# A change to a kernel

A Trainium2 kernel in raw Bass. Each change is traced through the code before it is run; then its result is given, and at the end why.

## The inputs

From the reference program:

~~~python
D_MODEL = 1024
BATCH = 1
SEQ = 256
DEPTH = 2
ATTN_HEAD_DIM = 64
ATTN_HEADS = D_MODEL // (2 * ATTN_HEAD_DIM)
ATTN_WIDTH = ATTN_HEADS * 2 * ATTN_HEAD_DIM
Q_BLOCK = 128
NUM_BUCKETS = 32
MAX_EXACT = NUM_BUCKETS // 2
MAX_DISTANCE = 128
SSD_D_INNER = 2 * D_MODEL
SSD_HEAD_DIM = 64
SSD_HEADS = SSD_D_INNER // SSD_HEAD_DIM
SSD_GROUPS = 4
SSD_D_STATE = 128
SSD_CONV = 4
SSD_CHUNK = 128
SSD_CONV_DIM = SSD_D_INNER + 2 * SSD_GROUPS * SSD_D_STATE
SSD_IN_DIM = 2 * SSD_D_INNER + 2 * SSD_GROUPS * SSD_D_STATE + SSD_HEADS
FFN_DIM = D_MODEL * 7 // 2
N_EXPERTS = 8
TOP_K = 2
NORM_EPS = 1e-6
kernel_name = "hybrid_diffattn_ssd_moe"
_drawn_inputs = setup_inputs
def setup_inputs(seed: int = 0) -> dict:
    key = jax.random.key(seed)
    ks = iter(jax.random.split(key, 40))
    n_even = (DEPTH + 1) // 2
    n_odd = DEPTH // 2
    def nrm(shape, scale):
        return jax.random.normal(next(ks), shape, jnp.float32) * scale
    def gain(shape):
        return 1.0 + nrm(shape, 0.02)
    dt0 = jnp.exp(jax.random.uniform(next(ks), (n_odd, SSD_HEADS), jnp.float32)
                  * (math.log(0.1) - math.log(0.001)) + math.log(0.001))
    dt_bias = dt0 + jnp.log(-jnp.expm1(-dt0))
    a_log = jnp.log(jax.random.uniform(next(ks), (n_odd, SSD_HEADS), jnp.float32, minval=1.0, maxval=16.0))
    return {
        "x": nrm((BATCH, SEQ, D_MODEL), 1.0),
        "rel_bias": nrm((NUM_BUCKETS, ATTN_HEADS), 0.5),
        "norm_mix": gain((DEPTH, D_MODEL)),
        "norm_ffn": gain((DEPTH, D_MODEL)),
        "attn_w_in": nrm((n_even, D_MODEL, 3 * ATTN_WIDTH), D_MODEL ** -0.5),
        "attn_q_gain": gain((n_even, ATTN_HEAD_DIM)),
        "attn_k_gain": gain((n_even, ATTN_HEAD_DIM)),
        "attn_lambda": nrm((n_even, 4, ATTN_HEAD_DIM), 0.1),
        "attn_subln": gain((n_even, 2 * ATTN_HEAD_DIM)),
        "attn_w_out": nrm((n_even, ATTN_WIDTH, D_MODEL), ATTN_WIDTH ** -0.5),
        "ffn_w_gate": nrm((n_even, D_MODEL, FFN_DIM), D_MODEL ** -0.5),
        "ffn_w_up": nrm((n_even, D_MODEL, FFN_DIM), D_MODEL ** -0.5),
        "ffn_w_down": nrm((n_even, FFN_DIM, D_MODEL), FFN_DIM ** -0.5),
        "ssd_w_in": nrm((n_odd, D_MODEL, SSD_IN_DIM), D_MODEL ** -0.5),
        "ssd_conv_w": nrm((n_odd, SSD_CONV, SSD_CONV_DIM), SSD_CONV ** -0.5),
        "ssd_conv_b": nrm((n_odd, SSD_CONV_DIM), 0.02),
        "ssd_dt_bias": dt_bias,
        "ssd_a_log": a_log,
        "ssd_d": gain((n_odd, SSD_HEADS)),
        "ssd_norm": gain((n_odd, SSD_D_INNER)),
        "ssd_w_out": nrm((n_odd, SSD_D_INNER, D_MODEL), SSD_D_INNER ** -0.5),
        "moe_router": nrm((n_odd, D_MODEL, N_EXPERTS), D_MODEL ** -0.5),
        "moe_w_gate": nrm((n_odd, N_EXPERTS, D_MODEL, FFN_DIM), D_MODEL ** -0.5),
        "moe_w_up": nrm((n_odd, N_EXPERTS, D_MODEL, FFN_DIM), D_MODEL ** -0.5),
        "moe_w_down": nrm((n_odd, N_EXPERTS, FFN_DIM, D_MODEL), FFN_DIM ** -0.5),
    }
def setup_inputs(seed=0):
    import zlib
    import numpy as np
    out = dict(_drawn_inputs(seed))
    spreads = {}
    factors = {}
    for name, (base, spread) in spreads.items():
        noise = np.random.default_rng([zlib.crc32(name.encode()), seed]).standard_normal(out[name].shape)
        drawn = base * np.exp(spread * noise) if base else spread * noise
        out[name] = __import__('jax').numpy.asarray(drawn.astype(out[name].dtype))
    for name, factor in factors.items():
        out[name] = (out[name] * factor).astype(out[name].dtype)
    return out
~~~

## The kernel

This version passes the check below. Parts that the changes do not touch are left out, as marked.

~~~python
import math
from contextlib import ExitStack
import numpy as np
import concourse.bass as bass
from concourse import mybir
F32 = mybir.dt.float32
F32R = mybir.dt.float32r
I32 = mybir.dt.int32
ALU = mybir.AluOpType
ACT = mybir.ActivationFunctionType
AX_X = mybir.AxisListType.X
P = 128
D = 1024
KD = D // P
T = 256
TT = T // P
HEADS = 8
HD = 64
# ... lines 19 to 21 left out
GROUPS = 4
NSTATE = 128
SH = 32
HPG = SH // GROUPS
E = 8
SLOTS = 96
# ... lines 28 to 36 left out
QUARTER = 1024
SLOT = 4096
# ... lines 39 to 45 stand in the diff
NCONST = _at
NORM_MIX, NORM_FFN, CONV_B, SSD_NORM, SUBLN, Q_GAIN, K_GAIN = 0, 16, 32, 56, 72, 73, 74
ROWS_B = 75
NDIST = 2 * P + P - 1
def constants():
    c = np.zeros((P, NCONST), np.float32)
    i = np.arange(P)
    def put(name, v):
        a, b = CONSTS[name]
        c[:, a:b] = v
    put("ident", np.eye(P))
    put("anti", np.eye(P)[::-1])
    put("mean_d", 1.0 / D)
    put("mean_hd", (i[:, None] // HD == i[None, :] // HD) / HD)
# ... lines 60 to 65 stand in the diff
    put("rank_of", (E - np.arange(E))[None, :])
    put("eps", EPS)
# ... lines 68 to 84 left out
class Chain:
    def __init__(self, eng, sem):
        self.eng, self.sem, self.n = eng, sem, 0
    def link(self, ins):
        self.n += 1
        ins.then_inc(self.sem, 1)
        self.eng.wait_ge(self.sem, self.n)
class Banks:
# ... lines 93 to 95 left out
        self.at = {}
    def plan(self, name, bank, tile=None):
        self.at[name] = (bank, self.count[bank], self.fulls[bank], tile)
        self.count[bank] += 1
        self.fulls[bank] += tile is None
    def claim(self, pe, name):
        b, k = self.at[name][:2]
        if k:
            pe.wait_ge(self.free[b], k)
    def finish(self, ins, name):
        assert self.at[name][3] is None
        ins.then_inc(self.full[self.at[name][0]], 1)
    def ready(self, eng, name):
        b, _, k, tile = self.at[name]
        if tile:
            self.tile_end(eng, tile)
        else:
            eng.wait_ge(self.full[b], k + 1)
    def release(self, ins, name):
        ins.then_inc(self.free[self.at[name][0]], 1)
    def released(self, eng, name):
        b, k = self.at[name][:2]
        eng.wait_ge(self.free[b], k + 1)
# ... lines 119 to 154 left out
def hybrid_trunk(nc, x, rel_bias, norm_mix, norm_ffn, attn_w_in, attn_q_gain, attn_k_gain, attn_lambda,
# ... lines 156 to 165 left out
    with ExitStack() as ctx:
        def sb(name, shape, dt=F32):
            return ctx.enter_context(nc.sbuf_tensor(name, shape, dt))
        def sem(name):
            return ctx.enter_context(nc.semaphore(name))
        cst = sb("cst", [P, NCONST])
# ... lines 172 to 175 left out
        small = sb("small", [P, 64])
# ... lines 177 to 182 left out
        def act_parts(at, *shape):
            names = " ".join("abcd"[:len(shape)])
# ... lines 185 to 190 stand in the diff
        ehidT_full = act_parts(4096, 2, 2, 4, P)
        hTg, ehidT = hTg_full[:, :, :, 0:SLOTS], ehidT_full[:, :, :, :, 0:SLOTS]
        HEAD = KD * T
        SLOT_AT = 3 * HEAD
# ... lines 195 to 201 left out
        def carve(spec, region, at, end):
            got = []
            for shape in spec:
                n = int(np.prod(shape))
                v = region[:, at:at + n]
                if len(shape) > 1:
                    names = " ".join("abc"[:len(shape)])
                    v = v.rearrange(f"p ({names}) -> p {names}", **{"abc"[i]: s for i, s in enumerate(shape)})
                got.append(v)
                at += n
            assert at <= end, (at, end)
            return got
        LAYER = (mem, HEAD, SLOT_AT + 3 * SLOT)
        qT, kT, V, oT, bias, A, L, lam_in, st, sqb, rq = carve(
            [(HEADS, T), (HEADS, T), (TT, D), (HEADS, T), (HEADS, T), (2, 384), (2, 2 * 384), (4 * HD,), (2, 16),
# ... lines 217 to 225 stand in the diff
        AT = slot_mem(3)[:, 0:HEADS * 384].rearrange("p (h n) -> p h n", h=HEADS)
        onehot, ubias = tables[0:BUCKETS + 1, 0:NDIST], tables[0:HEADS, 384:384 + NDIST]
# ... lines 228 to 254 left out
        def C(name, n=P):
            a, b = CONSTS[name]
            return cst[0:n, a:b]
        bank = [ctx.enter_context(nc.psum_tensor(f"bank{b}", [P, 512], F32)) for b in range(8)]
# ... lines 259 to 261 left out
        w_used = sem("w_used")
        def dense_tile_end(eng, tile):
            eng.wait_ge(w_used, 4 * DENSE[tile] + 4)
        B = Banks(full, free, dense_tile_end)
        DENSE_NORM = {("attn_out", 1): 1, ("ffn_down", NC_F - 1): 2}
        CONV_TILES = [("ssd_b", 0), ("ssd_c", 0)] + [("ssd_x", t) for t in range(4)]
        CORE_AT = {("ssd_x", 3): 0, ("ssd_z", 0): 1, ("ssd_z", 1): 2, ("ssd_z", 2): 3}
# ... lines 269 to 273 left out
        for at in range(28):
# ... lines 275 to 299 left out
        for b in range(4):
            B.plan(("ffn_acc", b), b, ("ffn_down", NC_F - 1) if b == 3 else None)
# ... lines 302 to 321 stand in the diff
        XNAT_BANK = {0: 5, 2: 6, 1: 7, 3: 0}
        B.plan("logits", 4)
# ... lines 324 to 375 left out
        h_ready = sem("h_ready")
        qk_sq, qk_rstd = sem("qk_sq"), sem("qk_rstd")
# ... lines 378 to 389 stand in the diff
        list_ready, this_ready = sem("list_ready"), sem("this_ready")
# ... lines 391 to 427 left out
        def _(sp):
            sp.dma_start(xin[:, :, :], x[0].rearrange("(a p) n -> p a n", p=P)).then_inc(in_x, 16)
            for q in range(4):
                sp.dma_start(quarter(view("attn_q", DENSE_SLOT[0]), q), quarter(SOURCE["attn_q"](0), q))\
                    .then_inc(in_first[q], 16)
                if q == 1:
                    sp.dma_start(cst[:, P:NCONST], const[:, P:NCONST]).then_inc(in_const, 16)
            for src, part, r0, c0 in (
# ... lines 436 to 443 left out
                sp.dma_start(rows[r0:r0 + n, part, c0:c0 + wd], src).then_inc(in_rows, 16)
            sp.dma_start(small[0:SH, 16:17], ssd_d[0].rearrange("(n a) -> n a", a=1)).then_inc(in_misc, 16)
            sp.dma_start(relb[0:BUCKETS, :], rel_bias).then_inc(in_misc, 16)
            sp.dma_start(onehot[:, :], hot).then_inc(in_misc, 16)
            sp.dma_start(lam_in, attn_lambda.rearrange("o a d -> o (a d)").broadcast_to([P, 4 * HD])).then_inc(in_lam, 16)
# ... lines 449 to 455 left out
            def job_tiles(e, job, first):
                for m, (kind, c) in enumerate(ET):
# ... lines 458 to 462 left out
                    elif slot < 3:
                        sp.wait_ge(y_ready, GROUPS)
# ... lines 465 to 477 left out
        def _(pool):
# ... lines 479 to 486 left out
            pool.dma_start(alog[:, 0, :], ssd_a_log[0:1, :].broadcast_to([P, SH])).then_inc(in_dt, 16)
            pool.dma_start(alog[:, 1, :], ssd_dt_bias[0:1, :].broadcast_to([P, SH])).then_inc(in_dt, 16)
# ... lines 489 to 497 left out
            for c in range(NC_F):
                for hf in range(2):
                    pool.wait_ge(gate_silu_done, 2 * c + hf + 1)
# ... lines 501 to 521 stand in the diff
            pool.wait_ge(token_rate, 1)
            pool.dma_start(gain_row, norm_ffn[1:2, :].broadcast_to([P, D])).then_inc(in_gain_row, 16)
# ... lines 524 to 557 left out
        def _(pe):
            def mm(o, lhsT, rhs, start, stop, shared=False):
                return nc.tensor.matmul(o, lhsT, rhs, start=start, stop=stop, skip_group_check=shared)
# ... lines 561 to 570 left out
            ones = sqT.rearrange("p k t -> p (k t)")
# ... lines 572 to 576 left out
            B.finish(nc.tensor.transpose(bank[2][:, 0:16], rows[0:16, 1, :], cst[0:16, 0:16]), "mix")
# ... lines 578 to 598 left out
            def project(tile, banks, q, fresh=None):
                if fresh and q == 0:
                    keep_busy(banks[0], 2)
                if fresh == 0 and q == 0:
                    keep_busy(banks[0], 3, 512, xin[:, 0, :])
                if fresh is not None:
                    pe.wait_ge(h_lo, 4 * fresh + q + 1)
                for j in range(2):
                    w = parts(tile, q, j)
                    k = 2 * q + j
                    for m in range(4):
                        last = three(bank[banks[m // 2]][:, (m % 2) * T:(m % 2 + 1) * T],
                                     [p[:, m * P:(m + 1) * P] for p in w], [h2[:, part, k, :] for part in range(2)],
                                     k == 0 and m % 2 == 0, k == KD - 1 and m % 2 == 1)
                last.then_inc(w_used, 1)
# ... lines 614 to 727 left out
            def step_products():
# ... lines 729 to 732 left out
                for tt in range(TT):
                    for k in range(KD):
                        last = mm(bank[1][:, tt * P:(tt + 1) * P], xT[:, k, tt * P:(tt + 1) * P],
                                  wdt[:, k, :].unsqueeze(1).broadcast_to([P, P // SH, SH]), k == 0, k == KD - 1)
                B.finish(last, "dt")
# ... lines 738 to 746 stand in the diff
                    B.claim(pe, ("xn", g, c))
                    for b in range(4):
                        last = nc.tensor.transpose(bank[B.at["xn", g, c][0]][:, b * P:(b + 1) * P],
                                                   xsT[:, 4 * g + b, c * P:(c + 1) * P], C("ident"))
# ... lines 751 to 760 stand in the diff
                    B.claim(pe, ("conv", 2 * t + hf))
                for q in range(4):
# ... lines 763 to 768 left out
                    project(tile, banks, q, 2 if t == 0 else None)
            for tile, g in CORE_AT.items():
# ... lines 771 to 815 stand in the diff
                        B.claim(pe, ("y_ms", g + 1))
# ... lines 817 to 946 left out
        def _(act):
# ... lines 948 to 951 left out
            def logs_and_exps():
                nc.scalar.preload_act_table_set("natural_log_exp_and_others")
# ... lines 954 to 993 left out
            def attention(at):
# ... lines 995 to 1003 left out
                if at in QK_MEAN_AT:
                    for hf in range(2):
# ... lines 1006 to 1011 left out
                        fn(rq[:, hf, :], rq[:, hf, :], ACT.Exp, scale=-0.5).then_inc(qk_rstd, 1)
# ... lines 1013 to 1016 left out
                if at in SCORES_AT:
                    h = SCORES_AT[at]
                    act.wait_ge(logit_ready, h + 1)
                    for m in range(2):
                        for qb in range(2):
                            a, n = m * 384 + qb * P, P + qb * P
                            j = 2 * m + qb
                            last = fn(L[:, h % 2, a:a + n], L[:, h % 2, a:a + n], ACT.Exp,
                                      bias=st[:, h % 2, 4 + j:5 + j], accum_out=st[:, h % 2, 8 + j:9 + j])
                    last.then_inc(p_ready, 1)
                if at in VALUES_AT:
                    b = VALUES_AT[at]
                    B.ready(act, ("o", b))
                    fn(qT[:, 2 * b:2 * b + 2, :], bank[VALUES_BANK[b]][:, :], ACT.Square).then_inc(o_sq, 1)
# ... lines 1031 to 1035 left out
                if at in O_MEAN_AT:
# ... lines 1037 to 1040 left out
                    fn(qT[:, 2 * b:2 * b + 2, :], qT[:, 2 * b:2 * b + 2, :], ACT.Exp, scale=-0.5).then_inc(o_rstd, 1)
            def silu_gate(c):
                for hf in range(2):
                    B.released(act, ("g", c, hf))
                    fn(sg[:, 2 * (c % 2) + hf, :], sg[:, 2 * (c % 2) + hf, :], ACT.Silu).then_inc(gate_silu_done, 1)
# ... lines 1046 to 1051 left out
            def conv_first_tap(t, halves):
                for i in halves:
                    B.released(act, ("conv", i))
                    if i >= 2:
                        act.wait_ge(conv_out, i - 1)
                    for j in range(2):
                        blk = conv_block(i) + j
                        last = fn(cvb[:, i % 2, j * T:(j + 1) * T], xr[:, i % 4, j * T:(j + 1) * T], ACT.Identity,
                                  bias=colB[:, CONV_B + blk:CONV_B + blk + 1], scale=colA[:, 72 + blk:73 + blk])
                    last.then_inc(conv_first, 1)
            def conv_silu(k):
                act.wait_ge(taps_done, k + 1)
                dest = BT if k < 2 else CT if k < 4 else xsT
                at = 2 * k - (0 if k < 2 else 4 if k < 4 else 8)
                fn(dest[:, at:at + 2, :], cvb[:, k % 2, :], ACT.Silu).then_inc(conv_out, 1)
            def ssd_decays():
                act.wait_ge(in_dt, 48)
                fn(alog[:, 0, :], alog[:, 0, :], ACT.Exp).then_inc(a_exp, 1)
# ... lines 1070 to 1091 stand in the diff
                        B.released(act, ("z", g, hf))
                    fn(zr[:, 4 * g:4 * g + 4, :], zr[:, 4 * g:4 * g + 4, :], ACT.Silu).then_inc(z_silu, 1)
            def gated_squares(groups):
                for g in groups:
                    act.wait_ge(gated, g + 1)
                    fn(zr[:, 4 * g:4 * g + 4, :], xsT[:, 4 * g:4 * g + 4, :], ACT.Square).then_inc(y_sq, 1)
            def y_rms(g):
# ... lines 1099 to 1105 stand in the diff
                act.wait_ge(y_ready, g + 1)
                if g in (1, 2):
                    dense_tile_end(act, ("ssd_z", 3))
# ... lines 1109 to 1125 left out
            for n, (kind, t) in enumerate(DT):
# ... lines 1127 to 1139 left out
                if before == ("ffn_gate", 1):
                    hidden_hi(0)
# ... lines 1142 to 1162 stand in the diff
                    logs_and_exps()
                if before == ("ssd_z", 2):
# ... lines 1165 to 1179 left out
                    squares(1)
                if before == ("ffn_down", NC_F - 1):
# ... lines 1182 to 1187 stand in the diff
                    gated_squares([2])
                    nc.scalar.preload_act_table(ACT.Silu)
# ... lines 1190 to 1208 left out
                    silu_gate(0)
                if (kind, t) == ("ssd_c", 0):
# ... lines 1211 to 1216 stand in the diff
                if n == 0:
                    act.wait_ge(lam_dot, 2)
                    fn(small[:, 22:24], small[:, 20:22], ACT.Exp).then_inc(lam_exp, 1)
                if (kind, t) == ("ffn_down", NC_F - 2):
# ... lines 1221 to 1235 stand in the diff
                    gated_squares([3])
                    logs_and_exps()
            def router_turns():
# ... lines 1239 to 1248 left out
                fn(cj[:, :, JOBS + 1], squared, ACT.Exp, scale=-0.5).then_inc(token_rate, 1)
            def gathered_first():
                for half in range(2):
                    gather_ready(act, half, 0)
                    for q in range(4):
                        d = 4 * half + q
                        last = fn(hTg[:, 0, d, :], bank[1 + 2 * half][:, q * SLOTS:(q + 1) * SLOTS], ACT.Identity,
                                  scale=colB[:, NORM_FFN + KD + d:NORM_FFN + KD + d + 1])
                    last.then_inc(hg_hi, 1)
            def second_weight():
                act.wait_ge(top_diff, 1)
                fn(tw[:, 1, 0:TT], tw[:, 0, 0:TT], ACT.Exp).then_inc(top_exp, 1)
# ... lines 1261 to 1267 left out
            def copy_result(job, halves=(0, 1)):
# ... lines 1269 to 1271 left out
                for half in halves:
                    fn(ynat[0:SLOTS, half * 512:(half + 1) * 512], bank[4 + half][0:SLOTS, :], ACT.Identity,
                       scale=this_weight).then_inc(y_ready_e, 1)
            def job_body(job, first=False):
# ... lines 1276 to 1294 left out
                def hidden_hi(c):
                    job_ready(act, ("hidT", c), job)
                    nc.scalar.copy(ehidT[:, c % 2, 0, :, :], bank[6][:, 0:4 * SLOTS].rearrange("p (k n) -> p k n", k=4)).then_inc(hid_hi, 1)
# ... lines 1298 to 1323 left out
        def _(dve):
# ... lines 1325 to 1421 left out
            def attention(at):
# ... lines 1423 to 1442 left out
                if at in RAW_SCALE_AT:
                    t = RAW_SCALE_AT[at]
                    dve.wait_ge(rstd_ready, 1)
                    for hf in range(2):
# ... lines 1447 to 1449 left out
                        src = two(bank[2 * (t % 2) + hf][:, :])
                        rate = rstd[:, 0:T].unsqueeze(1).broadcast_to([P, 2, T])
                        if t % 2 == 0:
                            src, rate = (v.rearrange("p a (b t) -> p a b t", b=TT) for v in (src, rate))
# ... lines 1454 to 1462 left out
                if at in O_SCALE_AT:
# ... lines 1464 to 1469 left out
                    tt_(place[:, 1], oT[:, pair, :], place[:, 0].bitcast(F32), ALU.subtract).then_inc(o_lo, 1)
# ... lines 1471 to 1486 left out
            def step_sizes():
# ... lines 1488 to 1495 left out
                stt(out=dta[:, :, :], in0=dtv[:, :, :], scalar=-1.0, in1=dtv[:, :, :], op0=ALU.mult,
                    op1=ALU.max).then_inc(sp_abs, 1)
            def decays():
# ... lines 1499 to 1513 stand in the diff
                if i >= 4:
                    dve.wait_ge(taps_done, i - 3)
                B.release(per_token(two(xr[:, i % 4, :]), two(bank[B.at["conv", i][0]][:, :])), ("conv", i))
            def conv_taps(i):
                dve.wait_ge(conv_first, i + 1)
                for tap in range(3):
                    sh = 3 - tap
                    for j in range(2):
                        blk = conv_block(i) + j
                        o = cvb[:, i % 2, j * T + sh:(j + 1) * T]
                        last = stt(out=o, in0=xr[:, i % 4, j * T:(j + 1) * T - sh],
                                   scalar=colA[:, 24 * tap + blk:24 * tap + blk + 1], in1=o, op0=ALU.mult, op1=ALU.add)
                    if tap < 2:
                        link(last)
                last.then_inc(taps_done, 1)
            def core_inputs(g):
                for c in range(TT):
# ... lines 1531 to 1533 left out
                    B.release(tt_(xd[:, g % 2, c * 512:(c + 1) * 512].rearrange("p (h d) -> p h d", d=HD),
                                  bank[B.at["xn", g, c][0]][:, :].rearrange("p (h d) -> p h d", d=HD),
                                  dtv[:, c, g * HPG:(g + 1) * HPG].unsqueeze(2).broadcast_to([P, HPG, HD]), ALU.mult),
# ... lines 1537 to 1570 stand in the diff
                    for j in range(2):
                        blk = 4 * g + 2 * half + j
                        last = stt(out=xsT[:, blk, :], in0=xsT[:, blk, :], scalar=dcol[:, blk:blk + 1],
                                   in1=bank[1 + half][:, j * T:(j + 1) * T], op0=ALU.mult, op1=ALU.add)
                    B.release(last, ("y", g, half))
# ... lines 1576 to 1587 left out
            def sum_gated(groups):
                for g in groups:
                    dve.wait_ge(y_sq, g + 1)
                    link(tt_(zr[:, 4 * g:4 * g + 2, :], zr[:, 4 * g:4 * g + 2, :], zr[:, 4 * g + 2:4 * g + 4, :], ALU.add))
                    tt_(zr[:, 4 * g, :], zr[:, 4 * g, :], zr[:, 4 * g + 1, :], ALU.add).then_inc(y_sum, 1)
# ... lines 1593 to 1611 left out
            for n, (kind, t) in enumerate(DT):
# ... lines 1613 to 1638 left out
                if before[0] == "ffn_down" and before[1] < NC_F - 2:
# ... lines 1640 to 1647 stand in the diff
                    conv_scale(2 * i + 1)
                if (kind, t) in CORE_AT:
# ... lines 1650 to 1655 stand in the diff
                    raw_lo(DENSE_NORM[before], 2)
# ... lines 1657 to 1660 left out
                if n == 0:
                    raw_lo(0, 3)
# ... lines 1663 to 1674 stand in the diff
                    ssd_norm(2)
# ... lines 1676 to 1699 left out
                if (kind, t) == ("ssd_c", 0):
                    conv_scale(0)
# ... lines 1702 to 1707 stand in the diff
                if n in SPLIT_LAST:
# ... lines 1709 to 1717 left out
                if (kind, t) == ("ssd_c", 0):
                    decays()
                    conv_taps(1)
# ... lines 1721 to 1731 stand in the diff
                    conv_taps(10)
                if before == ("ssd_z", 1):
# ... lines 1734 to 1738 left out
            def first_lo(q):
# ... lines 1740 to 1743 left out
                tt_(lo, quarter(w, q), hi.bitcast(F32), ALU.subtract).then_inc(w_lo, 1)
# ... lines 1745 to 1767 left out
            ts_(oh[:, 2, :], above, 2.0, None, ALU.is_lt).then_inc(sel_ready, 1)
# ... lines 1769 to 1792 left out
            def pass_places():
# ... lines 1794 to 1796 left out
                V_.tensor_copy(flag[:, 1:2], flag[:, 0:1]).then_inc(flag_ready, 1)
# ... lines 1798 to 1960 left out
~~~

## The check

Each version is built for the chip and then run in the instruction-level simulator with its race detector on. The run must end, and the outputs must be finite and agree with the reference within bounds. A version can fail by a data race, a semaphore race, a deadlock, NaN or inf, wrong values, a read of memory that it has not written, or a refusal by the build. The simulator fills memory that was never written with NaN and refuses most reads of bytes that still belong to an earlier tile.

## Change 1, to the kernel above

~~~diff
--- before.py
+++ after.py
@@ -39,7 +39,7 @@
 CONSTS = {}
 _at = 0
 for _name, _n in (("ident", 128), ("anti", 128), ("mean_d", 128), ("mean_hd", 128), ("mean_v", 128),
-                  ("mean_g", 128), ("upto", 128), ("before", 128), ("ones", 128), ("slot_no", SLOTS),
+                  ("mean_g", 128), ("before", 128), ("upto", 128), ("ones", 128), ("upto_again", 128), ("slot_no", SLOTS),
                   ("rank_of", E), ("eps", 1), ("one", 1), ("odd_even", 128), ("pair_of", 16), ("token", 2)):
     CONSTS[_name] = (_at, _at + _n)
     _at += _n
@@ -60,6 +60,7 @@
     put("mean_v", 1.0 / P)
     put("mean_g", 1.0 / (DI // GROUPS))
     put("upto", i[:, None] <= i[None, :])
+    put("upto_again", i[:, None] <= i[None, :])
     put("before", i[:, None] < i[None, :])
     put("ones", 1.0)
     put("slot_no", np.arange(SLOTS)[None, :])
@@ -185,6 +186,8 @@
             at += SPLITS * 2 * QUARTER
             return split_mem[:, at:at + int(np.prod(shape))].rearrange(
                 f"p ({names}) -> p {names}", **{"abcd"[i]: n for i, n in enumerate(shape)})
+        spread_mem = sb("spread_mem", [2 * SH, T + SH], F32R)
+        acsT, pick = spread_mem[:, 0:T], spread_mem[:, T:T + SH]
         h2 = act_parts(0, 2, KD, T)
         in2 = [act_parts(at, 2, 4, T) for at in (4096, 0, 2048)]
         hTg_full = act_parts(2048, 2, KD, P)
@@ -217,9 +220,9 @@
              (2, 512), (2, 512)], *LAYER)
         hid, sg = carve([(2, 4 * T), (4, 512)], *LAYER)
         hid = hid.rearrange("p b (f t) -> p b f t", f=4)
-        (xsT, BT, CT, xd, xw, Bn, cbm, stS, dec, eC, cvb, wdt, dtv, dta, da, acs, w0, alog, rg) = carve(
-            [(16, T), (4, T), (4, T), (2, 2 * 512), (2, 512), (2, P), (2, 2 * P), (2, 512), (4, 512), (2, 512),
-             (2, 512), (KD, SH), (TT, SH), (TT, SH), (TT, SH), (TT, SH), (SH,), (2, SH), (2, T)], *LAYER)
+        (xsT, BT, CT, xd, cbm, mix, cvb, wdt, dtv, dta, da, acs, alog, rg) = carve(
+            [(16, T), (4, T), (4, T), (2, 2 * 512), (2, T + P), (HPG, T + P), (2, 512), (KD, SH), (TT, SH), (TT, SH),
+             (TT, 2 * SH), (TT, SH), (2, SH), (2, T)], *LAYER)
         zr = slot_mem(3).rearrange("p (b t) -> p b t", b=16)
         xr = slot_mem(3)[:, 2048:4096].rearrange("p (b n) -> p b n", b=4)
         xin = slot_mem(3)[:, 0:TT * D].rearrange("p (a b) -> p a b", a=TT)
@@ -302,20 +305,25 @@
         B.plan(("ms", 2), 0), B.plan("dt", 1), B.plan("acs", 2)
         for i in range(10):
             B.plan(("conv", i), 4 + i % 4, CONV_TILES[i // 2])
+        CORE_BANKS = [(0, 3), (4, 5), (0, 3), (4, 5)]
         for g in range(GROUPS):
-            B.plan(("xn", g, 0), 7), B.plan(("cb", g), 6), B.plan(("xn", g, 1), 4 if g else 1)
+            B.plan(("xn", g, 0), 7), B.plan(("cb", g), 6), B.plan(("xn", g, 1), 1)
+            for hf in range(2):
+                if g:
+                    B.plan(("z", g - 1, hf), CORE_BANKS[g][hf], ("ssd_z", g - 1))
+                else:
+                    B.plan(("conv", 10 + hf), CORE_BANKS[g][hf], CONV_TILES[5])
             if g:
-                B.plan(("z", g - 1, 0), 0, ("ssd_z", g - 1)), B.plan(("z", g - 1, 1), 3, ("ssd_z", g - 1))
-            else:
-                B.plan(("conv", 10), 0, CONV_TILES[5]), B.plan(("conv", 11), 3, CONV_TILES[5])
-            B.plan(("state", g), 1)
+                for half in range(2):
+                    B.plan(("y", g - 1, half), 1 + half)
             for half in range(2):
-                for c in range(TT):
-                    B.plan(("ab", g, half, c), 4 + 2 * half + c)
-            for half in range(2):
-                B.plan(("y", g, half), 1 + half)
+                for i in range(2):
+                    B.plan(("ab", g, half, i), 7 - i)
+        B.plan(("y_ms", 0), 0)
         B.plan(("z", 3, 0), 6, ("ssd_z", 3)), B.plan(("z", 3, 1), 7, ("ssd_z", 3))
-        for g in range(GROUPS):
+        for half in range(2):
+            B.plan(("y", 3, half), 1 + half)
+        for g in range(1, GROUPS):
             B.plan(("y_ms", g), 4 + g)
         for b in range(4):
             B.plan(("ssd_acc", b), b, ("ssd_out", 3) if b == 3 else None)
@@ -378,12 +386,10 @@
         lam_dot, lam_exp, lam_ready = sem("lam_dot"), sem("lam_exp"), sem("lam_ready")
         logit_ready, p_ready, attn_ready = sem("logit_ready"), sem("p_ready"), sem("attn_ready")
         o_sq, o_rstd, o_ready, o_hi, o_lo = sem("o_sq"), sem("o_rstd"), sem("o_ready"), sem("o_hi"), sem("o_lo")
-        sp_abs, sp_ln, a_exp, da_ready, w0_arg, w0_ready = (sem(n) for n in (
-            "sp_abs", "sp_ln", "a_exp", "da_ready", "w0_arg", "w0_ready"))
+        sp_abs, sp_ln, a_exp, da_ready, acs_hi = (sem(n) for n in (
+            "sp_abs", "sp_ln", "a_exp", "da_ready", "acs_hi"))
         conv_first, conv_out = sem("conv_first"), sem("conv_out")
-        xw_ready, arg1_ready, dec_ready, m_ready, ce_ready = (sem(n) for n in (
-            "xw_ready", "arg1_ready", "dec_ready", "m_ready", "ce_ready"))
-        cbm_ready = sem("cbm_ready")
+        dec_ready, m_ready = sem("dec_ready"), sem("m_ready")
         z_silu, gated, y_sq, y_sum, y_rstd, y_ready = (sem(n) for n in ("z_silu", "gated", "y_sq", "y_sum", "y_rstd", "y_ready"))
         top_diff, top_exp, sel_ready, flag_ready = (sem(n) for n in ("top_diff", "top_exp", "sel_ready", "flag_ready"))
         place_ready = sem("place_ready")
@@ -501,21 +507,6 @@
                     s_ = sg[:, 2 * (c % 2) + hf, :].rearrange("p (a t) -> p a t", a=2)
                     nc.gpsimd.tensor_tensor(s_, s_, rstd[:, 0:T].unsqueeze(1).broadcast_to([P, 2, T]),
                                             ALU.mult).then_inc(gate_scaled, 1)
-            pool.wait_ge(w0_ready, 1)
-            for g in range(GROUPS):
-                B.released(pool, ("xn", g, 0))
-                if g >= 2:
-                    B.ready(pool, ("state", g - 2))
-                nc.gpsimd.tensor_tensor(xw[:, g % 2, :].rearrange("p (h d) -> p h d", d=HD),
-                                        xd[:, g % 2, 0:512].rearrange("p (h d) -> p h d", d=HD),
-                                        w0[:, g * HPG:(g + 1) * HPG].unsqueeze(2).broadcast_to([P, HPG, HD]),
-                                        ALU.mult).then_inc(xw_ready, 1)
-                for half in range(2):
-                    B.released(pool, ("ab", g, half, 1))
-                    nc.gpsimd.tensor_tensor(eC[:, half, :].rearrange("p (h l) -> p h l", l=P),
-                                            eC[:, half, :].rearrange("p (h l) -> p h l", l=P),
-                                            CT[:, g, P:T].unsqueeze(1).broadcast_to([P, 4, P]),
-                                            ALU.mult).then_inc(ce_ready, 1)
             for i in XNAT_BANK:
                 B.released(pool, ("xnat", i))
             pool.dma_start(out[0].rearrange("(a p) n -> p a n", p=P), xnat[:, :, :]).then_inc(summed, 16)
@@ -738,9 +729,13 @@
             def decay_products():
                 B.claim(pe, "acs")
                 pe.wait_ge(da_ready, 1)
-                for c in range(TT):
-                    mm(bank[2][:, c * SH:(c + 1) * SH], C("upto"), da[:, c, :], True, True)
-                B.finish(mm(bank[2][:, 64:64 + SH], C("ones"), da[:, 0, :], True, True), "acs")
+                columns, by_head = bank[2][:, 0:TT * SH], bank[2][0:2 * SH, TT * SH:TT * SH + T]
+                mm(columns[:, 0:SH], C("upto"), da[:, 0, 0:SH], True, True)
+                mm(columns[:, SH:2 * SH], C("upto"), da[:, 1, 0:SH], True, False)
+                mm(columns[:, SH:2 * SH], C("ones"), da[:, 0, 0:SH], False, True)
+                upto_ones = cst[:, CONSTS["upto"][0]:CONSTS["ones"][1]]
+                mm(by_head, da[:, 0, :], upto_ones, True, False)
+                B.finish(mm(by_head[:, P:T], da[:, 1, :], C("upto"), False, True), "acs")
             def group_inputs(g):
                 pe.wait_ge(conv_out, 4 + 2 * g + 2)
                 for c in range(TT):
@@ -751,10 +746,28 @@
                     B.finish(last, ("xn", g, c))
                     if c == 0:
                         B.claim(pe, ("cb", g))
-                        for cc in range(TT):
-                            mm(bank[6][:, cc * P:(cc + 1) * P], BT[:, g, cc * P:(cc + 1) * P],
-                               CT[:, g, cc * P:(cc + 1) * P], True, True)
-                        B.finish(nc.tensor.transpose(bank[6][:, T:T + P], BT[:, g, 0:P], C("ident")), ("cb", g))
+                        mm(bank[6][:, 0:T], BT[:, g, 0:P], CT[:, g, :], True, True)
+                        B.finish(mm(bank[6][:, T:T + P], BT[:, g, P:T], CT[:, g, P:T], True, True), ("cb", g))
+            def spread(g, half):
+                B.released(pe, "acs")
+                for i in range(2):
+                    B.claim(pe, ("ab", g, half, i))
+                    for j in range(2):
+                        h = g * HPG + 4 * half + 2 * i + j
+                        last = mm(bank[7 - i][:, j * T:(j + 1) * T], pick[:, h:h + 1].broadcast_to([2 * SH, P]),
+                                  acsT, True, True)
+                    B.finish(last, ("ab", g, half, i))
+            def group_output(g):
+                for half in range(2):
+                    B.claim(pe, ("y", g, half))
+                    pe.wait_ge(m_ready, 2 * g + half + 1)
+                    for q in range(4):
+                        o = bank[1 + half][HD * (q % 2):HD * (q % 2 + 1), (q // 2) * T:(q // 2 + 1) * T]
+                        h = 4 * half + q
+                        mm(o, xd[:, g % 2, h * HD:(h + 1) * HD], mix[:, h, 0:T], True, False)
+                        last = mm(o[:, P:T], xd[:, g % 2, 512 + h * HD:512 + (h + 1) * HD], mix[:, h, T:T + P],
+                                  False, True)
+                    B.finish(last, ("y", g, half))
             for t, tile in enumerate(CONV_TILES[:-1]):
                 banks = (4 + (2 * t) % 4, 5 + (2 * t) % 4)
                 for hf in range(2):
@@ -771,45 +784,23 @@
                 group_inputs(g)
                 for hf in range(2):
                     B.claim(pe, ("z", g - 1, hf) if g else ("conv", 10 + hf))
-                for q in range(2):
-                    project(tile, (0, 3), q)
-                B.claim(pe, ("state", g))
-                B.released(pe, ("cb", g))
-                pe.wait_ge(xw_ready, g + 1)
-                B.finish(mm(bank[1][:, :], Bn[:, g % 2, :], xw[:, g % 2, :], True, True), ("state", g))
-                for half in range(2):
-                    for c in range(TT):
-                        B.claim(pe, ("ab", g, half, c))
-                        for q in range(4):
-                            h = g * HPG + 4 * half + q
-                            last = mm(bank[4 + 2 * half + c][:, q * P:(q + 1) * P],
-                                      da[:, c, h:h + 1].broadcast_to([P, P]), C("upto"), True, True)
-                        B.finish(last, ("ab", g, half, c))
-                for q in range(2, 4):
-                    project(tile, (0, 3), q)
-                B.released(pe, ("xn", g, 1))
-                B.released(pe, ("state", g))
-                for half in range(2):
-                    B.claim(pe, ("y", g, half))
-                    pe.wait_ge(m_ready, 4 * g + 2 * half + 2)
-                    pe.wait_ge(ce_ready, 2 * g + half + 1)
-                    for q in range(4):
-                        o = bank[1 + half][HD * (q % 2):HD * (q % 2 + 1), (q // 2) * T:(q // 2 + 1) * T]
-                        ch = (4 * half + q) * HD
-                        mm(o[:, 0:P], xd[:, g % 2, ch:ch + HD], dec[:, 2 * half, q * P:(q + 1) * P], True, True)
-                        mm(o[:, P:T], xd[:, g % 2, 512 + ch:512 + ch + HD], dec[:, 2 * half + 1, q * P:(q + 1) * P],
-                           True, False)
-                        last = mm(o[:, P:T], stS[:, g % 2, ch:ch + HD], eC[:, half, q * P:(q + 1) * P], False, True)
-                    B.finish(last, ("y", g, half))
+                for q in range(4):
+                    project(tile, CORE_BANKS[g], q)
+                    if q == 0 and g:
+                        group_output(g - 1)
+                    if q < 2:
+                        spread(g, q)
             B.claim(pe, ("y_ms", 0))
             pe.wait_ge(y_sq, 1)
             for b in range(4):
-                last = mm(bank[4][:, 0:T], C("mean_g"), zr[:, b, :], b == 0, b == 3)
+                last = mm(bank[0][:, 0:T], C("mean_g"), zr[:, b, :], b == 0, b == 3)
             B.finish(last, ("y_ms", 0))
             for hf in range(2):
                 B.claim(pe, ("z", 3, hf))
             for q in range(4):
                 project(("ssd_z", 3), (6, 7), q)
+                if q == 0:
+                    group_output(3)
             def mean_of_next_group(g):
                 def at(q):
                     if q == 0 and g < GROUPS - 1:
@@ -1070,22 +1061,28 @@
                 act.wait_ge(sp_abs, 1)
                 chain.link(fn(dta[:, :, :], dta[:, :, :], ACT.Exp, scale=-1.0))
                 fn(dta[:, :, :], dta[:, :, :], ACT.Ln, bias=C("one")).then_inc(sp_ln, 1)
-            def core(g):
-                B.ready(act, ("state", g))
-                if g >= 2:
-                    B.ready(act, ("y", g - 2, 1))
-                B.release(nc.scalar.copy(stS[:, g % 2, :], bank[1][:, :]), ("state", g))
-                for half in range(2):
-                    for c in range(TT):
-                        if c == 0:
-                            B.released(act, ("ab", g, half, 0))
-                        else:
-                            act.wait_ge(arg1_ready, 2 * g + half + 1)
-                        fn(dec[:, 2 * half + c, :], dec[:, 2 * half + c, :], ACT.Exp).then_inc(dec_ready, 1)
-                    B.ready(act, ("ab", g, half, 1))
-                    if g:
-                        B.ready(act, ("y", g - 1, half))
-                    B.release(fn(eC[:, half, :], bank[4 + 2 * half + 1][:, :], ACT.Exp), ("ab", g, half, 1))
+            def decay_rows():
+                for i in range(2):
+                    nc.scalar.copy(pick[i * SH:(i + 1) * SH, :], cst[i * SH:(i + 1) * SH, i * SH:(i + 1) * SH])
+                B.ready(act, "acs")
+                nc.scalar.copy(acsT, bank[2][0:2 * SH, TT * SH:TT * SH + T]).then_inc(acs_hi, 1)
+            def core(g, half):
+                B.released(act, "acs")
+                if g:
+                    B.ready(act, ("y", g - 1, 1))
+                for i in range(2):
+                    B.ready(act, ("ab", g, half, i))
+                    for j in range(2):
+                        h = 4 * half + 2 * i + j
+                        src = bank[7 - i][:, j * T:(j + 1) * T]
+                        fn(mix[:, h, 0:T], src, ACT.Relu, bias=acs[:, 0, g * HPG + h:g * HPG + h + 1], scale=-1.0)
+                        last = fn(mix[:, h, T:T + P], src[:, P:T], ACT.Relu,
+                                  bias=acs[:, 1, g * HPG + h:g * HPG + h + 1], scale=-1.0)
+                    B.release(last, ("ab", g, half, i))
+                for i in range(2):
+                    B.released(act, ("ab", g, half, i))
+                o = mix[:, 4 * half:4 * half + 4, :]
+                fn(o, o, ACT.Exp, scale=-1.0).then_inc(dec_ready, 1)
             def gate_silu(groups):
                 for g in groups:
                     for hf in range(2):
@@ -1099,7 +1096,7 @@
                 B.ready(act, ("y_ms", g))
                 if g >= 2:
                     act.wait_ge(y_ready, g - 1)
-                B.release(fn(rg[:, g % 2, :], bank[4 + g][:, 0:T], ACT.Ln, bias=C("eps")), ("y_ms", g))
+                B.release(fn(rg[:, g % 2, :], bank[B.at["y_ms", g][0]][:, 0:T], ACT.Ln, bias=C("eps")), ("y_ms", g))
                 B.released(act, ("y_ms", g))
                 fn(rg[:, g % 2, :], rg[:, g % 2, :], ACT.Exp, scale=-0.5).then_inc(y_rstd, 1)
             def y_hi(g):
@@ -1142,21 +1139,14 @@
                 if before[0] == "ffn_down" and before[1] < NC_F - 2:
                     hidden_hi(before[1] + 1)
                 if before == ("ssd_c", 0):
-                    act.wait_ge(w0_arg, 1)
-                    fn(w0, w0, ACT.Exp).then_inc(w0_ready, 1)
+                    decay_rows()
                     conv_silu(0)
-                if before in CONV_TILES:
+                if before in CONV_TILES[1:-1]:
                     i = CONV_TILES.index(before)
-                    if i:
-                        if i == 5:
-                            nc.scalar.preload_act_table(ACT.Silu)
-                        conv_silu(2 * i - 1)
-                        conv_first_tap(i, (2 * i, 2 * i + 1))
-                        if i == 5:
-                            logs_and_exps()
-                if before == ("ssd_z", 0):
-                    nc.scalar.preload_act_table(ACT.Silu)
-                    conv_silu(10)
+                    conv_silu(2 * i - 1)
+                    conv_first_tap(i, (2 * i, 2 * i + 1))
+                if before == ("ssd_x", 3):
+                    conv_first_tap(5, (10,))
                 if before == ("ssd_z", 1):
                     nc.scalar.preload_act_table(ACT.Silu)
                     gate_silu([0, 1])
@@ -1182,6 +1172,16 @@
                     raw_hi(2, 2)
                     raw_hi(2, 3)
                     squares(2)
+                if before == ("ssd_x", 3):
+                    nc.scalar.preload_act_table(ACT.Silu)
+                    conv_silu(9)
+                    conv_first_tap(5, (11,))
+                    logs_and_exps()
+                if before == ("ssd_z", 0):
+                    nc.scalar.preload_act_table(ACT.Silu)
+                    conv_silu(10)
+                    conv_silu(11)
+                    logs_and_exps()
                 if before == ("ssd_z", 2):
                     gated_squares([1])
                 if before == ("ssd_z", 3):
@@ -1211,6 +1211,11 @@
                     logs_and_exps()
                     token_rms(2, T + TT)
                     conv_first_tap(0, (0, 1))
+                if (kind, t) == ("ssd_x", 3):
+                    conv_silu(8)
+                    logs_and_exps()
+                if (kind, t) in CORE_AT:
+                    core(CORE_AT[kind, t], 0)
                 attention(4 * n + 2)
                 split(n + 1, 1)
                 attention(4 * n + 3)
@@ -1221,15 +1226,10 @@
                     hidden_hi(NC_F - 1)
                 if (kind, t) == ("ssd_c", 0):
                     ssd_decays()
-                if before in CONV_TILES[1:-1]:
+                if before in CONV_TILES[1:-2]:
                     conv_silu(2 * CONV_TILES.index(before))
-                if (kind, t) == ("ssd_x", 3):
-                    logs_and_exps()
-                if before == ("ssd_z", 0):
-                    conv_silu(11)
-                    logs_and_exps()
                 if (kind, t) in CORE_AT:
-                    core(CORE_AT[kind, t])
+                    core(CORE_AT[kind, t], 1)
                 if before == ("ssd_z", 1):
                     gated_squares([0])
                 if before == ("ssd_z", 3):
@@ -1499,15 +1499,16 @@
                 dve.wait_ge(sp_ln, 1)
                 link(stt(out=dtv[:, :, :], in0=dtv[:, :, :], scalar=0.0, in1=dta[:, :, :], op0=ALU.max, op1=ALU.add))
                 dve.wait_ge(a_exp, 1)
-                stt(out=da[:, :, :], in0=dtv[:, :, :], scalar=-1.0,
-                    in1=alog[:, 0, :].unsqueeze(1).broadcast_to([P, TT, SH]), op0=ALU.mult,
-                    op1=ALU.mult).then_inc(da_ready, 1)
+                for c in range(TT):
+                    last = stt(out=da[:, c, :].rearrange("p (i h) -> p i h", i=2),
+                               in0=dtv[:, c, :].unsqueeze(1).broadcast_to([P, 2, SH]), scalar=-1.0,
+                               in1=alog[:, 0, :].unsqueeze(1).broadcast_to([P, 2, SH]), op0=ALU.mult, op1=ALU.mult)
+                last.then_inc(da_ready, 1)
             def decay_sums():
-                B.ready(dve, "acs")
+                dve.wait_ge(acs_hi, 1)
                 link(V_.tensor_copy(acs[:, :, :], bank[2][:, 0:TT * SH].rearrange("p (c h) -> p c h", c=TT)))
-                link(tt_(w0, bank[2][:, 64:64 + SH], acs[:, 0, :], ALU.subtract))
-                B.release(V_.tensor_copy(small[:, 30:31], small[:, 24:25]), "acs")
-                V_.tensor_copy(small[:, 31:32], small[:, 24:25]).then_inc(w0_arg, 1)
+                B.release(tt_(acsT[SH:2 * SH, :], bank[2][SH:2 * SH, TT * SH:TT * SH + T],
+                              acsT[SH:2 * SH, :].bitcast(F32), ALU.subtract), "acs")
             def conv_scale(i):
                 dve.wait_ge(rstd_ready, 3)
                 B.ready(dve, ("conv", i))
@@ -1537,34 +1538,12 @@
                               ("xn", g, c))
                     if c == 0:
                         B.ready(dve, ("cb", g))
-                        if g >= 2:
-                            B.ready(dve, ("state", g - 2))
-                        tt_(cbm[:, g % 2, :].rearrange("p (c l) -> p c l", l=P),
-                            bank[6][:, 0:T].rearrange("p (c l) -> p c l", l=P),
-                            C("upto").unsqueeze(1).broadcast_to([P, TT, P]), ALU.mult).then_inc(cbm_ready, 1)
-                        B.release(V_.tensor_copy(Bn[:, g % 2, :], bank[6][:, T:T + P]), ("cb", g))
-            def core(g):
-                for half in range(2):
-                    for c in range(TT):
-                        B.ready(dve, ("ab", g, half, c))
-                        if g and c == 0:
-                            B.ready(dve, ("y", g - 1, half))
-                        for q in range(4):
-                            h = g * HPG + 4 * half + q
-                            last = ts_(dec[:, 2 * half + c, q * P:(q + 1) * P],
-                                       bank[4 + 2 * half + c][:, q * P:(q + 1) * P], acs[:, c, h:h + 1], 0.0,
-                                       ALU.subtract, ALU.min)
-                        if c == 0:
-                            B.release(last, ("ab", g, half, 0))
-                        else:
-                            last.then_inc(arg1_ready, 1)
-                dve.wait_ge(cbm_ready, g + 1)
-                for half in range(2):
-                    for c in range(TT):
-                        dve.wait_ge(dec_ready, 4 * g + 2 * half + c + 1)
-                        o = dec[:, 2 * half + c, :].rearrange("p (h l) -> p h l", l=P)
-                        tt_(o, o, cbm[:, g % 2, c * P:(c + 1) * P].unsqueeze(1).broadcast_to([P, 4, P]),
-                            ALU.mult).then_inc(m_ready, 1)
+                        B.release(tt_(cbm[:, g % 2, :], bank[6][:, 0:T + P],
+                                      cst[:, CONSTS["upto"][0]:CONSTS["upto_again"][1]], ALU.mult), ("cb", g))
+            def core(g, half):
+                dve.wait_ge(dec_ready, 2 * g + half + 1)
+                o = mix[:, 4 * half:4 * half + 4, :]
+                tt_(o, o, cbm[:, g % 2, :].unsqueeze(1).broadcast_to([P, 4, T + P]), ALU.mult).then_inc(m_ready, 1)
             def skip(g):
                 for half in range(2):
                     B.ready(dve, ("y", g, half))
@@ -1640,8 +1619,6 @@
                     hidden_lo(before[1] + 1)
                 if before == ("ssd_z", 3):
                     scale_z(3)
-                if before in CORE_AT:
-                    skip(CORE_AT[before])
                 if before in CONV_TILES[1:-1]:
                     i = CONV_TILES.index(before)
                     conv_scale(2 * i)
@@ -1650,6 +1627,10 @@
                     core_inputs(CORE_AT[kind, t])
                 if before in CONV_TILES[1:-1]:
                     conv_taps(2 * i)
+                if before == ("ssd_x", 3):
+                    conv_taps(9)
+                if before == ("ssd_z", 0):
+                    conv_taps(11)
                 if before == ("ssd_out", 0):
                     sum_gated([3])
                 if before in (("attn_out", 1), ("ffn_down", NC_F - 1)):
@@ -1663,12 +1644,12 @@
                     sum_squares(0)
                 if before in (("attn_out", 1), ("ffn_down", NC_F - 1)):
                     raw_lo(DENSE_NORM[before], 3)
-                if before == ("ssd_z", 0):
-                    conv_taps(11)
                 if before == ("ssd_z", 1):
                     gate([0])
                 if before == ("ssd_z", 2):
                     ssd_norm(0)
+                if before in CORE_AT:
+                    skip(CORE_AT[before])
                 if before == ("ssd_z", 3):
                     ssd_norm(1)
                 if before == ("ssd_out", 0):
@@ -1702,6 +1683,8 @@
                     conv_scale(1)
                     conv_taps(0)
                     step_sizes()
+                if (kind, t) in CORE_AT:
+                    core(CORE_AT[kind, t], 0)
                 if n not in SPLIT_LAST:
                     attention(4 * n + 2)
                 scores(4 * n + 3)
@@ -1721,11 +1704,10 @@
                 if before in CONV_TILES[1:-2]:
                     conv_taps(2 * CONV_TILES.index(before) + 1)
                 if (kind, t) in CORE_AT:
-                    core(CORE_AT[kind, t])
+                    core(CORE_AT[kind, t], 1)
                 if (kind, t) == ("ssd_x", 3):
                     conv_scale(10)
                     conv_scale(11)
-                    conv_taps(9)
                 if kind == "ssd_z" and t < 3:
                     scale_z(t)
                 if before == ("ssd_x", 3):
~~~

### Trace

1. Hunks in order.
 - CONSTS: order becomes before, upto, ones, upto_again; `put("upto_again")` is added.
 - New buffer `spread_mem` [64, 288] F32R, split into `acsT` and `pick`.
 - SSD carve: xw, Bn, stS, dec, eC and w0 go; `mix` comes; cbm and da change shape; later offsets move.
 - Bank plans: `CORE_BANKS`, state gone, ab on 7 and 6, y_ms 0 on bank 0.
 - Semaphores: w0, xw, arg1, ce and cbm ones go; `acs_hi` comes.
 - Pool: xw and eC products go.
 - PE: decay_products, cb, `spread`, `group_output`, interleaving with project.
 - ACT: `decay_rows`, `core(g, half)`, conv_first_tap and conv_silu moved, y_rms bank lookup.
 - DVE: da doubled, decay_sums, one mask multiply, `core(g, half)`, skip and conv_taps(9) and (11) moved.

2. Constants. `upto_ones` spans upto and ones, 256 columns. The mask from `CONSTS["upto"][0]` to `CONSTS["upto_again"][1]` spans 384 = T + P. Source chunk 0 gets upto then ones; source chunk 1 gets upto_again. This matches cb, [0:T] from `BT[:, g, 0:P]` and [T:T+P] from `BT[:, g, P:T]`.

3. decay_products. Columns 32:64 start with upto·da[1] and add ones·da[0]. By-head occupies columns 64:320 and partitions 0:64; the start matmul writes all 256, then [P:T] accumulates. Does a later start in bank 2 damage the first groups? The Trainium skill's PSUM page says a first matmul clears bits, not data, and each earlier group is already complete. The values hold.

4. `acsT` and `pick`. da is doubled, so by-head rows 32:64 repeat 0:32. ACT copies the rounded value to all 64 rows and raises acs_hi; DVE waits for it and overwrites rows 32:64 with the remainder, then releases "acs". `pick` column h is one at rows h and 32+h, so spread sums high and low. PE waits `B.released(pe, "acs")`, which follows acs_hi and the pick copies. The subtraction has one PSUM input and aligned quadrants.

5. Did removing `dve.wait_ge(cbm_ready, g + 1)` expose cbm? The mask multiply releases cb on bank 6; spread claims `("ab", g, 0, 1)` on bank 6, ACT waits for it, dec_ready follows, and DVE waits dec_ready 2g+1. That chain carries the order.

6. Did removing `B.released(pe, ("xn", g, 1))` expose xd? Bank 1 order is dt, xn(0,1), xn(1,1), y(0,0), xn(2,1), y(1,0), xn(3,1), y(2,0), y(3,0). Claiming y(g,0) counts the xn(g,1) release.

7. Deadlock, trips 0, 1 and 3. For g=0, project q0, spread(0,0), q1, spread(0,1); ACT core(0,0) and core(0,1) feed dec_ready 1 and 2; DVE gives m_ready 1 and 2. For g=1, after q0, group_output(0) waits m_ready 2, then spread(1,0); ACT core(1,0) waits y(0,1), which is already issued. skip(0) runs in that same turn. For g=3, output follows ssd_z 3 q0 with m_ready 8. No cycle appears.

8. Conv order. conv_silu(8) runs in ssd_x 3, tap 10 needs conv_out 9, conv_silu(9) needs conv_taps(9), which sits after core_inputs(1). PE's group_inputs(1) needs conv_out 8, already met by silu 0 to 7. Tap 11 needs conv_out 10, then conv_taps(11) and silu 11. group_inputs(3) needs 12, reached in ssd_z 0. This proceeds.

9. Decay math: relu(acs_s − acs_l), then exp with scale −1, gives exp(min(acs_l − acs_s, 0)). acs[:, 1] is global, as is the spread. The state path is absorbed by the [0:T] product. Values agree.

10. The carve, in fp32 columns from the region's start. New: xsT, BT, CT end at 6144, xd 8192, cbm 8960, mix 12032, cvb 13056, wdt 13312, dtv 13376, dta 13440, da 13568, acs 13632, alog 13696, rg 14208. With HEAD 2048 the end is 16256, below 18432, so the assert holds. Outside the carve, growth is 1152 + 512 bytes; the total cannot be formed.

11. Who else owns those bytes? The attention carve has qT, kT, V, oT and bias ending at 10240, A 11008, L 12544, lam_in 12800, st 12832, sqb 13856, rq 14880. Old sizes put cvb's end at 15104, wdt at 15104:15360 and alog at 15648:15712, both beyond rq. New wdt at 13056:13312 and new alog at 13632:13696 lie inside sqb.

12. Does that matter in time? `pool.dma_start(alog[:, 0, :], ssd_a_log[0:1, :].broadcast_to([P, SH])).then_inc(in_dt, 16)` and its neighbour stand near the head of the Pool stream, before the gate_silu_done loop. The sqb block belongs to attention by the carve. The diff adds no wait to these DMAs. The old placement needed none against sqb. Lines 479 to 486, where one could stand, and sqb's writers are left out; no printed line orders the loads behind attention. ACT's `act.wait_ge(in_dt, 48)` only orders the later reader. On the printed lines a DMA writes sqb's bytes with nothing between, and alog's contents could be overwritten before `fn(alog[:, 0, :]...Exp)`.

13. Other spots: y_ms(0) on bank 0 follows z(1,0)'s release and precedes ssd_acc; y_ms 1 to 3 stay on 5 to 7. mix reuse waits y(g−1, 1) in ACT core. Dropping Pool's products removes only consumers of deleted buffers.

14. Weighing: the new math, banks and waits close. What remains is the shift of the early-loaded alog and wdt into attention's sqb. If the hidden Pool lines hold no wait on attention, the forecast is a data race reported before wrong decay values; a hidden wait there would let the version through.

Verdict before the run: it fails with a data race (chance of passing: 37 in 100).

### Result

The version passed the check. It also gave the right result on a Trainium2 chip.

## Why change 1 passed

A near version failed with a data race:

~~~text
PsumBankConflict: PSUM bank conflict (core 0): Activation READ(bank4) and the earlier DVE READ(bank4) both use PSUM bank 4, partitions 0-31, and nothing orders them: the earlier instruction is DVE instruction #523 and engine Activation is only synchronized with DVE instructions through #514.
Prior Instruction I-11417 : DVE TensorTensor wait:S[w_used]>=152 out=[dt.float32@mem_set+20480:[[34816, 128], [1, 512]]] in=[dt.float32@bank4_set:[[512, 128], [1, 512]], dt.float32@rstd_set:[[258, 128], [0, 2], [1, 256]]] op=AluOpType.mult  update:S[free4]++1
[cut]
~~~

From that version to this one:

~~~diff
--- before.py
+++ after.py
@@ -1097,5 +1097,5 @@
                 if g >= 2:
                     act.wait_ge(y_ready, g - 1)
-                B.release(fn(rg[:, g % 2, :], bank[4 + g][:, 0:T], ACT.Ln, bias=C("eps")), ("y_ms", g))
+                B.release(fn(rg[:, g % 2, :], bank[B.at["y_ms", g][0]][:, 0:T], ACT.Ln, bias=C("eps")), ("y_ms", g))
                 B.released(act, ("y_ms", g))
                 fn(rg[:, g % 2, :], rg[:, g % 2, :], ACT.Exp, scale=-0.5).then_inc(y_rstd, 1)
~~~

The easiest place to break is the move of one PSUM result. The plan now says `B.plan(("y_ms", 0), 0)` and PE writes `bank[0][:, 0:T]`, while `y_ms` 1 to 3 stay on banks 5 to 7. The Ln in `y_rms` must follow, and it does through `bank[B.at["y_ms", g][0]]`: for g = 0 it waits with `B.ready`, reads and releases the same bank 0. PE's claim there follows the release of `("z", 1, 0)`.

The near version differs only in that operand, `bank[4 + g]`. For g = 0 it waits on bank 0's count yet reads bank 4, where `CORE_BANKS[3]` now puts `("z", 2, 0)`. The message shows DVE reading bank 4 with `update:S[free4]++1`, writing at `mem_set+20480`, which is `zr` block 8, the first of group 2. Nothing orders ACT behind it: synchronised through #514, against #523. The message names the pair; that the Activation read is the g = 0 Ln follows from the one-line difference.

Two different engines must not touch one bank and quadrant unordered, reads included: the message enforces this and the Trainium skill's PSUM page states it. In the kernel before the change `y_ms` 0 was planned on bank 4, so `bank[4 + g]` and its wait agreed.

The trace in hindsight. Step 12 went wrong. Its overlap is real: `alog` at 13632 to 13696 lies in `sqb`, 12832 to 13856. But "no printed line orders the loads behind attention" was turned into a forecast, although the step itself said that the Pool lines ahead of those loads are left out. That supports an open question, not a race. The passing run reported none there; which line orders the loads is not printed.

Step 13 reached the right buffer and stopped early. "y_ms(0) on bank 0 follows z(1,0)'s release" checks the writer's claim but never the reader's address. Step 1 had listed "y_rms bank lookup", yet no step closed it. Three printed lines settle it: the plan on bank 0, the matmul into `bank[0][:, 0:T]`, and the Ln reading `bank[B.at["y_ms", g][0]]`.

The recounted carve offsets, the bank 1 order in step 6 and the semaphore counts in steps 7 and 8 agree with the code. Step 8 names one turn too early: `conv_silu(10)` and `conv_silu(11)` stand under `before == ("ssd_z", 0)`, and `before` is by its uses the previous tile, so conv_out 12 is reached in the turn of `ssd_z` 1, still ahead of `group_inputs(3)` in `ssd_z` 2.

To carry over. When a change moves a planned PSUM result to another bank, check that the plan, the writing matmul and every reader name the same bank, since a wait by name does not protect a read whose bank is computed separately. An overlap whose ordering lines are not printed stays an open question.
